# A change to a kernel

A Trainium2 kernel in Tile. Each change is traced through the code before it is run; then its result is given, and at the end why.

## The inputs

From the reference program:

~~~python
D_MODEL = 1024
BATCH = 1
SEQ = 1024
DEPTH = 1
N_META = 16
HEAD_DIM = 64
SWA_Q_HEADS = D_MODEL // (2 * HEAD_DIM)
SWA_KV_HEADS = max(SWA_Q_HEADS // 4, 1)
SWA_GROUP = SWA_Q_HEADS // SWA_KV_HEADS
FOX_HEADS = D_MODEL // (2 * HEAD_DIM)
SWA_Q_W = SWA_Q_HEADS * HEAD_DIM
SWA_KV_W = SWA_KV_HEADS * HEAD_DIM
FOX_W = FOX_HEADS * HEAD_DIM
D_MIX = SWA_Q_W + FOX_W
OFF_QA = SWA_Q_W
OFF_KA = OFF_QA + SWA_KV_W
OFF_VA = OFF_KA + SWA_KV_W
OFF_QB = OFF_VA + FOX_W
OFF_KB = OFF_QB + FOX_W
OFF_VB = OFF_KB + FOX_W
D_PROJ = OFF_VB + FOX_HEADS
WINDOW = 128
BLOCK = 128
N_BUCKETS = 32
MAX_DISTANCE = 128
D_FF = -(-8 * D_MODEL // (3 * 256)) * 256
EPS = 1e-6
NEG_INF = -1e30
kernel_name = "hymba_swa_sink_fox_t5bias_sandwich"
_drawn_inputs = setup_inputs
def setup_inputs(seed: int = 0) -> dict:
    key = jax.random.key(seed)
    ks = jax.random.split(key, 14)
    f32 = jnp.float32
    gain = lambda k: 1.0 + 0.05 * jax.random.normal(k, (DEPTH, D_MODEL), f32)
    return {
        "x": jax.random.normal(ks[0], (BATCH, SEQ, D_MODEL), f32),
        "meta_tokens": jax.random.normal(ks[1], (N_META, D_MODEL), f32),
        "rel_bias": 0.5 * jax.random.normal(ks[2], (N_BUCKETS, SWA_Q_HEADS), f32),
        "ln_pre_mix": gain(ks[3]),
        "ln_post_mix": gain(ks[4]),
        "ln_pre_ffn": gain(ks[5]),
        "ln_post_ffn": gain(ks[6]),
        "w_in": jax.random.normal(ks[7], (DEPTH, D_MODEL, D_PROJ), f32) * D_MODEL ** -0.5,
        "b_forget": jax.random.uniform(ks[8], (DEPTH, FOX_HEADS), f32, minval=1.0, maxval=5.0),
        "sinks": 0.5 * jax.random.normal(ks[9], (DEPTH, SWA_Q_HEADS), f32),
        "w_out": jax.random.normal(ks[10], (DEPTH, D_MIX, D_MODEL), f32) * D_MIX ** -0.5,
        "w_gate_up": jax.random.normal(ks[11], (DEPTH, D_MODEL, 2 * D_FF), f32) * D_MODEL ** -0.5,
        "w_down": jax.random.normal(ks[12], (DEPTH, D_FF, D_MODEL), f32) * D_FF ** -0.5,
    }
def setup_inputs(seed=0):
    import zlib
    import numpy as np
    out = dict(_drawn_inputs(seed))
    spreads = {}
    factors = {'sinks': 8.0}
    for name, (base, spread) in spreads.items():
        noise = np.random.default_rng([zlib.crc32(name.encode()), seed]).standard_normal(out[name].shape)
        drawn = base * np.exp(spread * noise) if base else spread * noise
        out[name] = __import__('jax').numpy.asarray(drawn.astype(out[name].dtype))
    for name, factor in factors.items():
        out[name] = (out[name] * factor).astype(out[name].dtype)
    return out
~~~

## The kernel

This version passes the check below. Parts that the changes do not touch are left out, as marked.

~~~python
import itertools
import math
from collections import deque
from contextlib import ExitStack
import numpy as np
import concourse.bass as bass
import concourse.tile as tile
from concourse import mybir
from concourse.masks import make_identity
from concourse._compat import with_exitstack
F32 = mybir.dt.float32
F32R = mybir.dt.float32r
# ... lines 13 to 16 left out
DRAM = bass.MemoryType.DRAM
P = 128
D = 1024
# ... lines 20 to 23 left out
NK = D // P
NT = SEQ // P
DFF = 2816
NF = DFF // P
NP = NF // 2
HALF = 512
# ... lines 30 to 83 left out
def hymba_kernel(ctx, tc, x, meta, rel_bias, g_pre_mix, g_post_mix, g_pre_ffn, g_post_ffn,
# ... lines 85 to 98 left out
    pe, act, dve, pool, sp = [Pinned(e, n) for e, n in (
        (nc.tensor, "pe"), (nc.scalar, "act"), (nc.vector, "dve"), (nc.gpsimd, "pool"), (nc.sync, "sp"))]
# ... lines 101 to 106 left out
    def split(src, hi, lo, hi_src=None):
        act.copy(hi, src if hi_src is None else hi_src)
        dve.tensor_tensor(lo, src, f(hi), op=ALU.subtract)
    def split_weights(src, hi, lo, n=1, lo_eng=None):
        m = src.shape[1] // n
        for i in range(n):
            c = slice(i * m, (i + 1) * m)
            pool.tensor_scalar(hi[:, c], src[:, c], 1.0, 1.0, op0=ALU.mult, op1=ALU.mult)
            (lo_eng or dve).tensor_tensor(lo[:, c], src[:, c], f(hi[:, c]), op=ALU.subtract)
    dram = ctx.enter_context(tc.tile_pool(name="dram", bufs=1, space=DRAM))
    cp = ctx.enter_context(tc.tile_pool(name="consts", bufs=1, side="left"))
    ws = ctx.enter_context(tc.tile_pool(name="wstage", bufs=1, side="right"))
    def raw_tile(name, shape=(P, NK, P)):
        return ws.tile(list(shape), F32, name=name, tag="raw", bufs=3)
# ... lines 121 to 128 left out
    bias_dram = dram.tile([8, P, VROW], F32, name="bias_dram")
    cum_dram = dram.tile([8, L], F32, name="cum_dram")
    mix_dram = dram.tile([D, SEQ], F32, name="mix_dram")
    h1_dram = dram.tile([SEQ, D], F32, name="h1_dram")
    act_dram = {n: [dram.tile([P, HALF], F32, name=f"act{n}_{i}") for i in range(NP)] for n in ("11", "12", "22", "1", "2", "3", "4")}
    down_dram = {n: [dram.tile([P, HALF], F32, name=f"down{n}_{i}") for i in range(NP)] for n in ("1", "2", "3", "4")}
    def rstd_of(ss, pl, name):
        v = pl.tile([P, 1], F32, name=name + "v", tag="rsv", bufs=4)
        r = pl.tile([P, 1], F32, name=name + "r", tag="rsr", bufs=4)
        pool.tensor_scalar(v, ss, 1.0 / D, EPS, op0=ALU.mult, op1=ALU.add)
# ... lines 139 to 155 left out
    def ps(tag, name, shape=(P, 512)):
        tag, n = {"S": ("X", 5), "T": ("X", 5), "O": ("O", 1), "G": ("G", 2)}[tag]
# ... lines 158 to 162 left out
    def load_in(later=False):
        c0 = w_order[len(w_ready)]
        raw = raw_tile(f"wi{c0}")
        sp.dma_start(raw, w_in[0, :, c0:c0 + P].rearrange("(k p) c -> p k c", p=P))
        if c0 == 640:
            both = ap_.tile([P, 2, NK, P], F32R, name="wva", tag="v", bufs=2)
            hi, lo = both[:, 0], both[:, 1]
# ... lines 170 to 173 left out
        if later:
            return (lambda: pool.tensor_scalar(hi, raw, 1.0, 1.0, op0=ALU.mult, op1=ALU.mult),
                    lambda eng: eng.tensor_tensor(lo, raw, f(hi), op=ALU.subtract))
# ... lines 177 to 183 left out
    def load_x(t, pl, tag, bufs=3):
# ... lines 185 to 213 left out
    for half in range(2):
        pb = ps("S", f"pgain{half}")
# ... lines 216 to 219 left out
    def split_bias():
# ... lines 221 to 224 left out
        dve.tensor_tensor(tabr[SEL_LO:], tabx[SEL_LO:], f(tabr[SEL_LO:]), op=ALU.subtract)
    def bias_vector(h, engines):
        vec = ap_.tile([P, VROW], F32, name=f"vec{h}", tag="qs", bufs=4)
        for s0, s1 in ((0, 336), (336, VL)):
            pb = ps("S", f"pb{h}{s0}")[:, :s1 - s0]
# ... lines 230 to 233 left out
    def norm_sums(t):
        n, xt = NM if t < 0 else P, xt_of[t]
        hn = ap_.tile([P, D], F32, name=f"hn{t}", tag="P", bufs=4)
# ... lines 237 to 240 left out
        pool.tensor_scalar(v[:n], ss[:n], 1.0 / D, EPS, op0=ALU.mult, op1=ALU.add)
# ... lines 242 to 260 left out
    def project(dst, w, c0, n):
        hi, lo = w
        for k in range(NK):
# ... lines 264 to 268 left out
            yield 3 * n * PE_NS
    def q_tiles(name):
        return [ap_.tile([P, SEQ], F32R, name=f"qs{name}{e}", tag="qs", bufs=4) for e in "eo"]
    def q_chunk(w, qs, c, name):
        g = ps("G", f"pq{name}{c}")
        yield from project(g, w, NM + c * 512, 512)
        cs = slice(c * 512, (c + 1) * 512)
        for e in range(2):
            h, l = slice(e * 64, e * 64 + 64), slice(64 - e * 64, 128 - e * 64)
            act.mul(qs[e][h, cs], g[h], 0.125)
            dve.scalar_tensor_tensor(qs[e][l, cs], g[h], 0.125, f(qs[e][h, cs]), op0=ALU.mult, op1=ALU.subtract)
    def v_chunk(w, vt, vm, i, name):
        c0, n = CHUNKS[i]
        g = ps("G", f"pv{name}{i}")
        yield from project(g[:, :n], w, c0, n)
        st = ap_.tile([P, 384], F32, name=f"vst{name}{i}", tag="vst", bufs=1)
        act.copy(st[:, :n], g[:, :n])
        def transposes():
            off = 0
            if i == 0:
# ... lines 289 to 291 left out
                for r in (0, 32):
                    act.copy(vm[r:r + NM, :, 0:64], src)
                    dve.tensor_tensor(vm[r:r + NM, :, 64:128], src, f(vm[0:NM, :, 0:64]), op=ALU.subtract)
# ... lines 295 to 304 left out
    def ka_chunk(w, i):
        c0, n = CHUNKS[i]
        g = ps("G", f"pka{i}")
        yield from project(g[:, :n], w, c0, n)
        for e in range(2):
# ... lines 310 to 312 left out
            if i == 0:
                m = g[h, 0:NM].unsqueeze(1).broadcast_to([64, NT, NM])
                act.copy(kda[e][h, :, 0:NM], m)
                dve.tensor_tensor(kla[e][h, :, 0:NM], m, f(kda[e][h, :, 0:NM]), op=ALU.subtract)
# ... lines 317 to 324 left out
    def run(g):
        for _ in g:
            pass
    ready_tiles = [0]
    def first_chunks():
        for i, tiles in enumerate((1, 4, 7)):
            yield tiles
            if i < 2:
                yield from v_chunk(wv, va, vma, i, "a")
            if i == 1:
                yield from q_chunk(wq, qs_of[0], 0, "a0")
            yield from ka_chunk(wk, i)
            if i == 2:
                yield from v_chunk(wv, va, vma, i, "a")
                yield from q_chunk(wq, qs_of[0], 1, "a0")
# ... lines 340 to 351 left out
    def warm_up(n):
        w = ps("S", f"warm{len(warm)}", (P, 4, P))
# ... lines 354 to 403 left out
    dve.tensor_tensor(wf[:, :, 8:16], wf_raw, f(wf[:, :, 0:8]), op=ALU.subtract)
# ... lines 405 to 407 left out
    def fill_step():
        while queue:
            label, g, held = queue[0]
            got = held.pop() if held else next(g, None)
            if got is None:
                queue.popleft()
                done.add(label)
# ... lines 415 to 433 left out
    def fill_q(c):
        if c >= 2:
            yield f"att{c - 2}"
        w = take_w(c * P)
        qs_of[c] = q_tiles(f"a{c}")
        for i in range(2):
            yield from q_chunk(w, qs_of[c], i, f"a{c}")
    def fill_gates():
        fT = ap_.tile([16, L], F32, name="fT", tag="cum", bufs=2)
        for i in range(3):
            c0, n = CHUNKS[i]
            g = ps("G", f"pf{i}")
            for k in range(NK):
                pe.matmul(g[0:16, :n], wf[:, k, :], hnh[:, k, c0:c0 + n], start=k == 0, stop=False)
                pe.matmul(g[0:16, :n], wf[:, k, :], hnl[:, k, c0:c0 + n], start=False, stop=k == NK - 1)
                yield 2 * n * PE_NS
# ... lines 450 to 452 left out
    def fill_gates2():
# ... lines 454 to 461 left out
        for r, t in ((slice(0, NM), slice(0, 1)), (slice(0, P), slice(1, 9))):
            dve.tensor_copy(z[r, t], tp[r, t, 0:8])
            dve.tensor_tensor(z[r, t], tp[r, t, 8:16], z[r, t], op=ALU.add)
        yield 9 * TR_NS
        dve.tensor_tensor(z, z, bfb.unsqueeze(1).broadcast_to([P, 9, 8]), op=ALU.add)
# ... lines 467 to 470 left out
        dve.tensor_scalar(w1, e1, 2.0, None, op0=ALU.add)
# ... lines 472 to 474 left out
        dve.tensor_scalar(a1, w2, 2.0 / 17, 2.0 / 15, op0=ALU.mult, op1=ALU.add)
        for d in (13, 11, 9, 7, 5, 3, 1):
            dve.tensor_tensor(a1, a1, w2, op=ALU.mult)
            dve.tensor_scalar(a1, a1, 2.0 / d, None, op0=ALU.add)
        dve.tensor_tensor(a1, a1, w1, op=ALU.mult)
        dve.tensor_scalar(z, z, 0.0, None, op0=ALU.max)
        dve.tensor_tensor(a1, a1, z, op=ALU.add)
        gate["a1"] = a1
    def fill_gates3():
        a1 = gate["a1"]
        spT = ap_.tile([8, L], F32, name="spT", tag="cum", bufs=2)
        for i, ts_ in enumerate(((0, 1, 2, 3), (4, 5, 6, 7), (8,))):
# ... lines 487 to 494 left out
            yield len(ts_) * TR_NS
        dve.tensor_tensor_scan(spT, spT, spT, 0.0, op0=ALU.add, op1=ALU.bypass)
# ... lines 497 to 499 left out
    def fill_v():
# ... lines 501 to 503 left out
        for i in range(3):
            yield from v_chunk(wv, vt, vm, i, "b0")
    def fill_pair(p):
        if p == 0:
            vt, vm = early_v
        else:
# ... lines 510 to 512 left out
            for i in range(3):
                yield from v_chunk(wv, vt, vm, i, f"b{p}")
                if i == 1:
                    yield f"att{p + 2}"
        wq = take_w(768 + p * P)
        qs = q_tiles(f"b{p}")
        yield from q_chunk(wq, qs, 0, f"b{p}")
# ... lines 520 to 522 left out
        yield "att1" if p == 0 else f"att{p + 3}e"
        for i in range(3):
            c0, n = CHUNKS[i]
            g = ps("G", f"pk{p}{i}")
            yield from project(g[:, :n], wk, c0, n)
            cs = slice(c0, c0 + n)
            for e in range(2):
                h, o = slice(e * 64, e * 64 + 64), slice(64 - e * 64, 128 - e * 64)
                act.copy(kd[e][h, cs], g[h, :n])
                dve.tensor_tensor(kl[e][h, cs], g[h, :n], f(kd[e][h, cs]), op=ALU.subtract)
# ... lines 533 to 535 left out
        yield from q_chunk(wq, qs, 1, f"b{p}")
        flush()
        ops_of[p] = vt, vm, qs, kd, kl
    def o_out(o, cols, half_shape, mix, mcols, e, name):
# ... lines 540 to 542 left out
        dve.tensor_tensor(mcols(mix, h), cols(o, h), tmp[h], op=ALU.add)
# ... lines 544 to 554 left out
        def __init__(self, cost, emit, after, gives=None, latency=0.0, before=None):
# ... lines 556 to 564 left out
    class Window:
# ... lines 566 to 573 left out
        def scores(self):
# ... lines 575 to 578 left out
            self.p = pt_ = ap_.tile([P, 4, BW], F32, name=f"P{c}{u}", tag="P", bufs=4)
            mx, ls, nm, es = [ap_.tile([P, 2, 2], F32, name=f"{x}{c}{u}", tag=x, bufs=4) for x in ("mx", "ls", "nm", "es")]
            nsb = nsink[:, 2 * c:2 * c + 2].unsqueeze(1).broadcast_to([P, 2, 2])
            def row(j, e):
                b = 2 * u + j
                c0, w = (0, WSLOT) if b == 0 else (WSLOT * (b - 1) + NM, BW)
                s = ps("S", f"s{c}{b}{e}")
# ... lines 586 to 588 left out
                dve.tensor_tensor_reduce(
                    out=pt_[:, 2 * j + e, BW - w:], in0=s[:, :w], in1=bt[:, e, BW:] if b == 0 else bt[:, e, 0:BW],
                    scale=1.0, scalar=NEG, op0=ALU.add, op1=ALU.max, accum_out=mx[:, j, e:e + 1])
# ... lines 592 to 597 left out
                if e == 1 and j == 1:
                    dve.tensor_tensor(es, nm, nsb, op=ALU.subtract)
                    act.activation(es, es, AF.Exp)
                    dve.tensor_tensor(ls, ls, es, op=ALU.add)
# ... lines 602 to 608 left out
        def outputs(self):
# ... lines 610 to 614 left out
            def t_meta():
# ... lines 616 to 620 left out
                dve.tensor_tensor(pm[32:32 + NM], tm, f(pm[0:NM]), op=ALU.subtract)
# ... lines 622 to 652 left out
    class Forget:
# ... lines 654 to 663 left out
        def scores(self):
# ... lines 665 to 671 left out
            def block(i):
# ... lines 673 to 686 left out
                def add_max(c0, c1, s, s0, bias):
                    dve.tensor_tensor_reduce(
                        out=st["p"][:, c0:c1], in0=s[:, c0 - s0:c1 - s0], in1=bias, scale=1.0, scalar=NEG,
                        op0=ALU.add, op1=ALU.max, accum_out=st["mx"][:, st["n"]:st["n"] + 1])
                    st["n"] += 1
                def chunk(c0, c1):
                    if c0 == 0:
                        begin()
                    s = ps("S", f"sf{name}{i}_{c0}")
# ... lines 696 to 717 left out
        def outputs(self):
# ... lines 719 to 726 left out
            def t_meta():
# ... lines 728 to 731 left out
                dve.tensor_tensor(pm[32:32 + NM, 0:256], tp[0:NM, 0:256], f(pm[0:NM, 0:256]), op=ALU.subtract)
# ... lines 733 to 797 left out
    def load_rows(w, r, pl, tag, bufs, name, eng=0):
        raw = raw_tile(f"r{name}", (P, D))
# ... lines 800 to 804 left out
    def down_parts(dst, acts, ws_, t, half):
# ... lines 806 to 808 left out
        for i, ((ah, al), (wh, wl)) in enumerate(zip(acts, ws_)):
# ... lines 810 to 812 left out
            if i % 2 and i < n - 1:
                yield
    def down(*a):
        for _ in down_parts(*a):
            pass
    def rows_to_y(name, acts, wos, tiles, first, cost):
        for t in tiles:
            for half in range(2):
# ... lines 821 to 823 left out
                if first:
                    act.copy(ys, g)
                else:
                    dve.tensor_tensor(ys, g, ys, op=ALU.add)
                yield cost
# ... lines 829 to 832 left out
        raw = raw_tile(f"r{name}", (P, D))
# ... lines 834 to 848 left out
    def load_out_3():
        w2 = load_wo(2)
        both = ap_.tile([P, 2, D], F32R, name="mab", tag="v", bufs=2)
        m2 = load_parts(mix_dram, 2, both[:, 0], both[:, 1], "ma2")
# ... lines 853 to 856 left out
        raw = raw_tile(f"mb{ch}{c}", (P, 512))
# ... lines 858 to 867 left out
    def post_norm(t):
        y = y_of[t]
        dve.scalar_tensor_tensor(y, y, r_of[t], gpost[0], op0=ALU.mult, op1=ALU.mult)
        dve.tensor_tensor(y, y, xt_of[t], op=ALU.add)
        sp.dma_start(h1_dram[t * P:(t + 1) * P, :], y)
    def early_norm(t):
        square_sum(t, "ry", junk[0])
        yield
        post_norm(t)
        yield
        square_sum(t, "rh", junk[0])
        yield
    junk = []
    def fox_and_norm(*a):
        norms = deque()
        for i, cost in enumerate(rows_to_y(*a)):
            yield cost
# ... lines 885 to 903 left out
            load_x(t, ws, "raw")
        junk.append(raw_tile("junk", (P, D)))
        return [m4, m5, m6, (mix7[0][:, 0], mix7[0][:, 1])]
    units = [Window(c, u) for c in range(4) for u in range(4)]
    for p in range(3):
        units += [Forget(p, e, j) for e in range(2) for j in range(4)]
    units += [Forget(3, e, j) for jj in (0, 2) for e in range(2) for j in (jj, jj + 1)]
    done.add("q0")
    enqueue("q1", fill_q(1))
    enqueue("gates1", fill_gates())
    enqueue("q2", fill_q(2))
    enqueue("gates2", fill_gates2())
    enqueue("v0", fill_v())
    enqueue("q3", fill_q(3))
    enqueue("gates", fill_gates3())
    for p in range(4):
        enqueue(f"p{p}", fill_pair(p))
    def begin_unit(un):
        if un.label == "p0":
            need("gates")
        need(un.label)
        un.prepare()
        return un.scores()
    pinned.add("pe")
    credit[0] = FILL_FIRST
    fill()
    play([], begin_unit(units[0]), FILL_RATE0)
    for i, un in enumerate(units):
        nxt = begin_unit(units[i + 1]) if i + 1 < len(units) else []
        if isinstance(un, Forget) and (un.p, un.e, un.j) == (2, 1, 2):
            out_a = load_out_1(0)
        if yp is None and "p3" in done:
            hn_st.close()
            wap, wa_st = open_pool("wo", "right")
            yp, y_st = open_pool("y", "right")
            y_of.extend(yp.tile([P, D], F32, name=f"y{t}") for t in range(NT))
            ma, wa = load_out_2()
            enqueue("A", rows_to_y("pya", out_a[0] + ma, out_a[1] + wa, range(NT), True, 6 * 512 * PE_NS))
            mb, wb = load_out_3()
            mc, wc = load_out_1(3)
            enqueue("B", rows_to_y("pyb", mb + mc, wb + wc, range(NT), False, 6 * 512 * PE_NS))
        play(un.outputs(), nxt, un.rate())
        if isinstance(un, Window):
            if un.u == 3:
                done.add(f"att{un.c}")
        elif un.p < 3:
            if un.j == 3:
                done.add(f"att{un.p + 4}" + ("" if un.e else "e"))
        elif (un.e, un.j) == (1, 1):
            m0 = load_out_fox()
            enqueue("C", rows_to_y("pyc", m0[2:], wos_b[2:], range(4), False, 6 * 512 * PE_NS))
            enqueue("D", fox_and_norm("pyd", m0[:2], wos_b[:2], range(4), False, 6 * 512 * PE_NS))
    need("D")
    pinned.clear()
    psA.close()
    att_st.close()
    gup, gu_st = open_pool("gu", "left")
    h2p, h2_st = open_pool("hn2", "left")
    b_op = {n: [h2p.tile([P, 4, HALF], F32R, name=f"b{n}{x}") for x in "hl"] for n in ("11", "21", "22")}
    t3l = h2p.tile([P, 4, HALF], F32R, name="bt3l")
    snp, snap_st = open_pool("snap", "left")
    bp, b_st = open_pool("bst", "left")
    gfb = bp.tile([P, D], F32, name="gfb", tag="gfb", bufs=1)
    sp.dma_start(gfb, g_pre_ffn[0].partition_broadcast(P))
    psB_st = ExitStack()
    psB = psB_st.enter_context(tc.tile_pool(name="psB", bufs=1, space=PSUM, reuse_waits="tile"))
    def half_out(t, half):
        g = psB.tile([P, 512], F32, name=f"pz{t}{half}", tag="G", bufs=6)
        yield from down_parts(g, mh, wos_b, t - 4, half)
        ys = y_of[t][:, half * 512:half * 512 + 512]
        yield lambda: dve.tensor_tensor(ys, g, ys, op=ALU.add)
    for t in range(2, NT, 2):
        pair = h2p.tile([P, 2, D], F32, name=f"xt{t}", tag="late", bufs=3)
        for i in range(2):
            xt_of[t + i] = pair[:, i]
            sp.dma_start(xt_of[t + i], x[0, (t + i) * P:(t + i + 1) * P, :])
    def second_norm(t):
        y = y_of[t]
        dve.scalar_tensor_tensor(y, y, r_of[t], gfb, op0=ALU.mult, op1=ALU.mult)
    def halves(t):
# ... lines 984 to 996 stand in the diff
        for j in range(4):
            pe.transpose(tp[:, j, :], src[:, j * P:(j + 1) * P], ident)
        cs = slice(t % 4 * P, (t % 4 + 1) * P)
        hi, lo = [x[:, :, cs] for x in b_op[n]]
# ... lines 1001 to 1007 stand in the diff
        if home == "o":
            o_n[0] += 1
            if o_n[0] % 4 == 0:
                return mix71.rearrange("p a (k c) -> p a k c", k=4)
            return opp.tile([P, 2, 4, P], F32R, name=name, tag="op", bufs=3)
        pl, tag = (gup, "gu") if home == "g" else (ws, "whl")
        return pl.tile([P, 2, 4, P], F32R, name=name, tag=tag, bufs=4)
    def load_gu(f_, x):
        raw = raw_tile(f"wg{'gu'[x]}{f_}")
        c0 = x * DFF + f_ * P
        sp.dma_start(raw, w_gate_up[0, :, c0:c0 + P].rearrange("(k p) c -> p k c", p=P))
        return raw
    a_op = {}
    def split_op(f_, n, src, eng=None):
        o = a_op[f_, n] = op_tile(f"a{n}_{f_}")
        if eng is pool:
            pool.tensor_scalar(o[:, 0], src, 1.0, 1.0, op0=ALU.mult, op1=ALU.mult)
        else:
            act.copy(o[:, 0], src)
        dve.tensor_tensor(o[:, 1], src, f(o[:, 0]), op=ALU.subtract)
    def prepare_gate(f_, eng):
        raw = load_gu(f_, 0)
        def parts():
            for n, k in (("11", 0), ("12", 4)):
                split_op(f_, n, raw[:, k:k + 4], eng)
                yield
        return parts()
    def combos(f_, homes):
        g, u = load_gu(f_, 0), load_gu(f_, 1)
        a11, a12, a21, a22 = g[:, 0:4], g[:, 4:8], u[:, 0:4], u[:, 4:8]
        c1, c2 = [homes(f"cw{f_}{i}") for i in range(2)]
        s1, s2, s3, s4 = c1[:, 0], c1[:, 1], c2[:, 0], c2[:, 1]
        blocks_of[f_] = {"11": a11, "12": a12, "22": a22, "s1": s1, "s2": s2, "s3": s3, "s4": s4}
        def first():
            pool.tensor_tensor(s1, a21, a22, op=ALU.add)
            pool.tensor_tensor(s2, s1, a11, op=ALU.subtract)
        def second():
            pool.tensor_tensor(s3, a11, a21, op=ALU.subtract)
            pool.tensor_tensor(s4, a12, s2, op=ALU.subtract)
        return first, second
    blocks_of = {}
    def cw_tile(name):
        return fp.tile([P, 2, 4, P], F32, name=name, tag="cw", bufs=2)
    def split_block(f_, n):
        split_op(f_, n, blocks_of[f_][n])
    def product(dst, f_, an, bn, fresh, last, part=None):
        (bh, bl), a = b_op[bn], a_op[f_, an]
        for k in range(4) if part is None else range(2 * part, 2 * part + 2):
            pe.matmul(dst, a[:, 0, k], bh[:, k], start=fresh and k == 0, stop=False, skip_group_check=True)
            pe.matmul(dst, a[:, 0, k], bl[:, k], start=False, stop=False, skip_group_check=True)
            pe.matmul(dst, a[:, 1, k], bh[:, k], start=False, stop=last and k == 3, skip_group_check=True)
# ... lines 1059 to 1066 stand in the diff
            for part in range(2):
                product(b, f_, an, bn, True, i == 3, part)
                if part == 0:
                    yield None
# ... lines 1071 to 1081 stand in the diff
                yield from half_out(t, half)
        for f_ in SNAP + tuple(f_ for f_ in range(N_AHEAD) if f_ not in SNAP):
            yield from first_products(f_)
    work = blocks()
    follow = []
    def unit(n=1):
        for _ in range(n):
            got = next(work, None)
            for x in follow:
                x()
            follow[:] = [got] if got else []
    def first_sum(t):
        if 2 <= t < NT:
# ... lines 1095 to 1101 stand in the diff
            square_sum(n + 1, "rh", junk[0])
        unit(2)
        second_norm(n)
        if n:
            transposes(halves(n - 1)[0], "11", n - 1)
        unit()
        if n:
            transposes(halves(n - 1)[1], "21", n - 1)
        unit()
        post_norm(n + 2)
        first_sum(n + 3)
        if gate:
            run(gate)
    third = {}
    for n in range(4, 10):
        gate = prepare_gate(preps[n], act) if n in preps else None
        if n < 7:
            square_sum(n + 1, "rh", junk[0])
        if n == 6:
            b_op["t2"], b_op["t4"] = [[wap.tile([P, 4, HALF], F32R, name=f"bt{i}{x}", tag="wo", bufs=4) for x in "hl"]
                                      for i in (2, 4)]
            t1h, t1l, t3h = [h2p.tile([P, 4, HALF], F32R, name=f"b{x}", tag="late", bufs=3) for x in ("t1h", "t1l", "t3h")]
            b_op["t1"], b_op["t3"] = (t1h, t1l), (t3h, t3l)
        if n >= 6:
            late = rows_of[n - 2]
            transposes(late["t3"], "t3", n - 2, third[n - 2])
        if n < NT:
            second_norm(n)
        if 5 <= n < 9:
            first, second, third[n - 1] = combine_rows(n - 1)
            first()
        if n == 4:
            transposes(halves(3)[0], "11", 3)
        unit()
        if n >= 6:
            transposes(late["t1"], "t1", n - 2, (lambda: post_norm(n + 2)) if n + 2 < NT else lambda: None)
        elif n == 5:
            transposes(halves(4)[1], "22", 4, lambda: post_norm(7))
        else:
            post_norm(6)
        unit()
        if n == 4:
            transposes(halves(3)[1], "21", 3)
        elif 6 <= n < 9:
            transposes(halves(n - 1)[1], "22", n - 1)
        first_sum(n + 3)
        if 5 <= n < 9:
            second()
        if n == 7:
            early = iter((raw_tile("cw00", (P, 2, 4, P)), bp.tile([P, 2, 4, P], F32, name="cw01", tag="gfb", bufs=1)))
            pending = combos(0, lambda name: next(early))
            pending[0]()
        elif n == 8:
            pending[1]()
# ... lines 1156 to 1165 stand in the diff
    for n in ("s1", "s2", "s4", "s3", "22"):
        split_block(0, n)
    b_st.close()
    y_st.close()
    fp, f_st = open_pool("ffn", "right")
    opp, op_st = open_pool("op", "left")
    s_of, p5_of = {}, {}
    def s_tile(f_, c):
        s_of[f_, c] = fp.tile([P, HALF], F32, name=f"s{f_}{c}", tag="s", bufs=6)
        return s_of[f_, c]
    def after(f_, n):
        b1, b2, b3 = [banks.get((f_, i)) for i in (1, 2, 3)]
        p1 = p1_of.get(f_)
        def read(to, b):
            if p1 is None:
                act.copy(to, b)
            else:
                dve.tensor_tensor(to, b, p1, op=ALU.add)
        if n == 1:
            act.copy(s_tile(f_, 0), b1)
        elif n == 5:
            p5_of[f_] = fp.tile([P, HALF], F32, name=f"p5_{f_}", tag="p5", bufs=2)
            read(p5_of[f_], b2)
        elif n == 6:
            read(s_tile(f_, 1), b1)
        elif n in (2, 3):
            s = s_of[f_, n - 2]
            dve.tensor_tensor(s, b3 if n == 2 else b2, s, op=ALU.add)
            act.activation(s, s, AF.Silu)
        elif n == 7:
            dve.tensor_tensor(p5_of[f_], b1, p5_of[f_], op=ALU.add)
        else:
            if p1 is not None:
                dve.tensor_tensor(p1, b1, p1, op=ALU.add)
            dve.tensor_tensor(s_of[f_, 0], b1 if p1 is None else p1, s_of[f_, 0], op=ALU.mult)
            dve.tensor_tensor(s_of[f_, 1], p5_of[f_], s_of[f_, 1], op=ALU.mult)
    recipe = {1: (1, "11", "11", True, False), 5: (2, "s1", "t1", True, False), 6: (1, "s2", "t2", False, False),
              2: (3, "12", "21", True, True), 7: (1, "s3", "t3", False, False), 3: (2, "s4", "22", False, True),
              4: (1, "22", "t4", False, True)}
    def multiply(f_, n, beside=lambda: None):
        i, an, bn, fresh, last = recipe[n]
        if n == 6 and f_ in SNAP:
            banks[f_, 1], fresh = bank(f"q4_{f_}"), True
        if (f_, i) not in banks:
            banks[f_, i] = bank(f"q{i}_{f_}", "T" if i == 2 and f_ < 2 else "G")
        product(banks[f_, i], f_, an, bn, fresh, last)
        if f_ >= N_AHEAD:
            beside()
        after(f_, n)
        if f_ < N_AHEAD:
            beside()
    def combined(name, tag, op, a, b):
        r = fp.tile([P, HALF], F32, name=name, tag=tag, bufs=2)
        pool.tensor_tensor(r, a, b, op=op)
        return r
    def store_acts(i):
        a11, a21, a12, a22 = [s_of[2 * i + j, c] for j in range(2) for c in range(2)]
        for n, x in (("11", a11), ("12", a12), ("22", a22)):
            sp.dma_start(act_dram[n][i], x)
        s1 = combined(f"s1_{i}", "S", ALU.add, a21, a22)
        sp.dma_start(act_dram["1"][i], s1)
        s2 = combined(f"s2_{i}", "S", ALU.subtract, s1, a11)
        sp.dma_start(act_dram["2"][i], s2)
        pool.tensor_tensor(a21, a11, a21, op=ALU.subtract)
        sp.dma_start(act_dram["3"][i], a21)
        s4 = combined(f"s4_{i}", "S", ALU.subtract, a12, s2)
        sp.dma_start(act_dram["4"][i], s4)
    def store_down(i):
        r = fp.tile([P, 2, 2, HALF], F32, name=f"rd{i}", tag="rd", bufs=1)
        sp.dma_start(r, w_down[0, 2 * i * P:2 * (i + 1) * P, :].rearrange("(j p) (h c) -> p j h c", p=P, h=2))
        (b11, b12), (b21, b22) = [[r[:, j, h] for h in range(2)] for j in range(2)]
        pool.tensor_tensor(b22, b22, b12, op=ALU.subtract)
        pool.tensor_tensor(b12, b12, b11, op=ALU.subtract)
        pool.tensor_tensor(b11, b22, b11, op=ALU.add)
        pool.tensor_tensor(b21, b21, b11, op=ALU.subtract)
        for n, x in (("1", b12), ("2", b11), ("3", b22), ("4", b21)):
            sp.dma_start(down_dram[n][i], x)
    def block(j, h):
        return [w_down[0, (2 * i + j) * P:(2 * i + j + 1) * P, h * HALF:(h + 1) * HALF] for i in range(NP)]
    prods = [(act_dram["11"], block(0, 0), "X", True), (act_dram["1"], down_dram["1"], "Y", True),
             (act_dram["2"], down_dram["2"], "X", False), (act_dram["4"], block(1, 1), "Y", False),
             (act_dram["3"], down_dram["3"], "X", False), (act_dram["12"], block(1, 0), "Y", True),
             (act_dram["22"], down_dram["4"], "X", False)]
    steps = [(q, i) for q in range(len(prods)) for i in range(NP)]
    n_last = len(steps) - NP
    raw_of, parts_of = {}, {}
    def load(n):
        q, i = steps[n]
        raw_of[n] = r = raw_tile(f"rab{n}", (P, 2, HALF)) if n < 3 else sp_.tile([P, 2, HALF], F32, name=f"rab{n}", tag="r", bufs=4)
        for k, src in enumerate(prods[q][:2]):
            sp.dma_start(r[:, k], src[i])
    def split_step(n):
        r = raw_of.pop(n)
        parts_of[n] = []
        for k in range(2):
            if n < n_last:
                pl, tag = (gup, "gu") if n % 4 < 2 else (ws, "whl")
                hl = pl.tile([P, 2, HALF], F32R, name=f"hl{n}{k}", tag=tag, bufs=4)
            else:
                hl = last.tile([P, 2, HALF], F32R, name=f"hl{n}{k}")
            act.copy(hl[:, 0], r[:, k])
            dve.tensor_tensor(hl[:, 1], r[:, k], f(hl[:, 0]), op=ALU.subtract)
            parts_of[n].append(hl)
    held = None
# ... lines 1270 to 1275 stand in the diff
        if f_ + 1 < NF:
            first, second = pending
            parts = [lambda n=n: split_block(f_ + 1, n) for n in names]
            if len(order) < len(names):
                s2, s3 = parts[1:3], parts[3:5]
                parts = [parts[0], lambda: [c() for c in s2], lambda: [c() for c in s3]] + parts[5:]
            s0, s1 = parts[0:2]
            parts[0] = lambda: (first(), s0())
            parts[1] = lambda: (second(), s1())
        parts = iter(parts)
        for i, n in enumerate(order):
            if n == 4 and ahead:
                held = f_
                next(parts, lambda: None)()
                continue
            if i == 0 and ahead:
                if f_ in SNAP:
                    s_of[f_, 0] = early_of[f_]
                    act.activation(early_of[f_], early_of[f_], AF.Silu)
                else:
                    after(f_, 1)
                    after(f_, 2)
            multiply(f_, n, next(parts, lambda: None))
            if i == 0 and held is not None and held != f_:
                multiply(held, 4)
                held = None
        if f_ + 2 < NF:
            pending = combos(f_ + 2, cw_tile)
        j = f_ - 1
        if j > 0 and j % 2:
            store_acts(j // 2)
            store_down(j // 2)
    store_down(NP - 1)
    store_acts(NP - 1)
    pinned.difference_update(("pe", "act", "dve", "pool"))
    op_st.close()
    snap_st.close()
    h2_st.close()
    f_st.close()
    wa_st.close()
    psB_st.close()
    psC = ctx.enter_context(tc.tile_pool(name="psC", bufs=1, space=PSUM, reuse_waits="tile"))
    rows, rows_st = open_pool("rows", "left")
    last, last_st = open_pool("last", "left")
    sp_, s_st = open_pool("stage", "right")
    y = [rows.tile([P, D], F32, name=f"ff{t}") for t in range(NT)]
    gpost2 = rows.tile([P, D], F32, name="gpost2")
    X = [psC.tile([P, HALF], F32, name=f"px{i}", tag="X0" if i < 2 else "X1", bufs=2) for i in range(2)]
    Y = [psC.tile([P, HALF], F32, name=f"py{i}", tag="Y", bufs=4) for i in range(4)]
    X += [psC.tile([P, HALF], F32, name=f"px{i}", tag="X1", bufs=2) for i in range(2, 4)]
    def products(n, tiles):
        q, i = steps[n]
        a, b = parts_of[n]
        banks, fresh = {"X": X, "Y": Y}[prods[q][2]], prods[q][3]
        for t in tiles:
            ts_ = slice(t * P, (t + 1) * P)
            for k, (ah, bh) in enumerate(((0, 0), (0, 1), (1, 0))):
                pe.matmul(banks[t], a[:, ah, ts_], b[:, bh], start=fresh and i == 0 and k == 0,
                          stop=i == NP - 1 and k == 2, skip_group_check=True)
    def half(t, h):
        return y[t][:, h * HALF:(h + 1) * HALF]
    sums, h1_of = {}, {}
    def half_sum(t, h, src):
        if t not in sums:
            sums[t] = rows.tile([P, 2], F32, name=f"sf{t}")
        junk = rows.tile([P, HALF], F32, name=f"jk{t}{h}", tag="jk", bufs=2)
        act.activation(junk, src, AF.Square, accum_out=sums[t][:, h:h + 1])
        dve.tensor_tensor(half(t, h), src, gpost2[:, h * HALF:(h + 1) * HALF], op=ALU.mult)
    def load_h1(t):
        h1_of[t] = raw_tile(f"h1{t}", (P, D))
        sp.dma_start(h1_of[t], h1_dram[t * P:(t + 1) * P, :])
    def last_norm(t):
        sa = rows.tile([P, 1], F32, name=f"sa{t}")
        dve.tensor_tensor(sa, sums[t][:, 0:1], sums[t][:, 1:2], op=ALU.add)
        r = rstd_of(sa, ws, f"rf{t}")
        for h in range(2):
            hs = slice(h * HALF, (h + 1) * HALF)
            dve.scalar_tensor_tensor(half(t, h), half(t, h), r, h1_of[t][:, hs], op0=ALU.mult, op1=ALU.add)
            sp.dma_start(out[0, t * P:(t + 1) * P, hs], half(t, h))
    def product_done(q):
        for t in range(4):
# ... lines 1357 to 1362 left out
            elif q == 3:
                dve.tensor_tensor(half(t, 1), Y[t], half(t, 1), op=ALU.add)
                half_sum(t, 1, half(t, 1))
            elif q == 4:
                dve.tensor_tensor(half(t + 4, 1), X[t], half(t + 4, 1), op=ALU.add)
                half_sum(t + 4, 1, half(t + 4, 1))
            elif q == 5:
                if t == 3:
                    load_h1(t)
                dve.tensor_tensor(half(t, 0), Y[t], half(t, 0), op=ALU.add)
# ... lines 1373 to 1376 left out
    early = n_last
    for n in range(n_last):
# ... lines 1379 to 1388 left out
        if n >= NP and n % 5 == 0 and early < len(steps):
            load(early)
            split_step(early)
            early += 1
# ... lines 1393 to 1396 left out
    while early < len(steps):
        load(early)
        split_step(early)
        early += 1
# ... lines 1401 to 1413 left out
def kernel(**inputs):
# ... lines 1415 to 1422 left out
    for i, (shape, dtype) in enumerate(_OUTS):
# ... lines 1424 to 1429 left out
~~~

## The check

Each version is built for the chip and then run in the instruction-level simulator with its race detector on. The run must end, and the outputs must be finite and agree with the reference within bounds. A version can fail by a data race, a semaphore race, a deadlock, NaN or inf, wrong values, a read of memory that it has not written, or a refusal by the build. The simulator fills memory that was never written with NaN and refuses most reads of bytes that still belong to an earlier tile. Tile gives a tile its slot at its first write; tiles of one tag take their slots in the order in which the code first writes them, while other ready work may be reordered; a deadlock over slots is found when the kernel is built.

## Change 1, to the kernel above

~~~diff
--- before.py
+++ after.py
@@ -984,13 +984,13 @@
         return y_of[t][:, 0:HALF], y_of[t][:, HALF:]
     def combine_rows(t):
         (b11, b21), (b12, b22) = halves(t - 4), halves(t)
-        t3, t1, t2, t4 = c = [bp.tile([P, HALF], F32, name=f"c{n}_{t}", tag="cb", bufs=6) for n in (3, 1, 2, 4)]
-        rows_of[t] = dict(zip(("t3", "t1", "t2", "t4"), c))
+        t3, t1 = [bp.tile([P, HALF], F32, name=f"c{n}_{t}", tag="cb", bufs=4) for n in (3, 1)]
+        rows_of[t] = {"t3": t3, "t1": t1, "t2": b11, "t4": b21}
         def first():
             pool.tensor_tensor(t3, b22, b12, op=ALU.subtract)
             pool.tensor_tensor(t1, b12, b11, op=ALU.subtract)
-        return (first, lambda: pool.tensor_tensor(t2, t3, b11, op=ALU.add),
-                lambda: dve.tensor_tensor(t4, b21, t2, op=ALU.subtract))
+        return (first, lambda: pool.tensor_tensor(b11, t3, b11, op=ALU.add),
+                lambda: dve.tensor_tensor(b21, b21, b11, op=ALU.subtract))
     rows_of = {}
     def transposes(src, n, t, between=lambda: None):
         tp = psB.tile([P, 4, P], F32, name=f"tz{n}{t}", tag="T", bufs=2)
@@ -1001,7 +1001,7 @@
         act.copy(hi, tp)
         between()
         dve.tensor_tensor(lo, tp, f(hi), op=ALU.subtract)
-    op_homes = iter("gggg" + "wwww" + "gg" + "ggwww" + "oooow" + "ggggo" + "wwwwo" + "ggggo" + ("wwwwooo" + "ggggooo") * NF)
+    op_homes = iter("gggg" + "wwww" + "gggg" + "wwwwg" + "oooog" + "wwwwo" + "ggggo" + "wwwwo" + "ggggo" + ("wwwwooo" + "ggggooo") * NF)
     o_n = [0]
     def op_tile(name):
         home = next(op_homes)
@@ -1059,8 +1059,19 @@
     def bank(name, tag="G"):
         return psB.tile([P, HALF], F32, name=name, tag=tag, bufs=6 if tag == "G" else 2)
     banks = {}
-    N_AHEAD, SNAP = 5, (3, 4)
+    N_AHEAD, SNAP = 6, (3, 4, 5)
     p1_of, early_of = {}, {}
+    snap_dram = dram.tile([P, 2, HALF], F32, name="snap_dram")
+    def keep(f_, b):
+        dve.tensor_tensor(early_of[f_], b, p1_of[f_], op=ALU.add)
+        if f_ == 5:
+            for i, x in enumerate((p1_of[f_], early_of[f_])):
+                sp.dma_start(snap_dram[:, i], x)
+    def bring_back(f_):
+        early_of[f_] = s_tile(f_, 0)
+        p1_of[f_] = fp.tile([P, HALF], F32, name=f"p1_{f_}", tag="s", bufs=6)
+        for i, x in enumerate((p1_of[f_], early_of[f_])):
+            sp.dma_start(x, snap_dram[:, i])
     def first_products(f_):
         for i, (an, bn) in ((1, ("11", "11")), (3, ("12", "21"))):
             banks[f_, i] = b = bank(f"q{i}_{f_}")
@@ -1071,11 +1082,11 @@
             if f_ not in SNAP:
                 yield lambda: None
             elif i == 1:
-                both = snp.tile([P, 2, HALF], F32, name=f"early{f_}")
+                both = (snp if f_ < 5 else bp).tile([P, 2, HALF], F32, name=f"early{f_}")
                 p1_of[f_], early_of[f_] = both[:, 0], both[:, 1]
                 yield lambda f_=f_, b=b: act.copy(p1_of[f_], b)
             else:
-                yield lambda f_=f_, b=b: dve.tensor_tensor(early_of[f_], b, p1_of[f_], op=ALU.add)
+                yield lambda f_=f_, b=b: keep(f_, b)
     def blocks():
         for t in range(4, 8):
             for half in range(2):
@@ -1095,7 +1106,7 @@
             square_sum(t, "ry", junk[0])
     pinned.update(PINB)
     first_sum(2)
-    preps = {0: 3, 1: 4, 4: 0, 5: 1, 6: 2}
+    preps = {0: 3, 1: 4, 4: 5, 5: 0, 6: 1, 7: 2}
     for n in range(4):
         gate = prepare_gate(preps[n], act) if n in preps else None
         if n:
@@ -1156,10 +1167,11 @@
         unit()
         if n >= 6:
             transposes(late["t2"], "t2", n - 2)
-        if n >= 7:
+        if n >= 6:
             unit()
-        if n >= 6:
             transposes(late["t4"], "t4", n - 2)
+        if 7 <= n < 9:
+            unit()
         if gate:
             run(gate)
     unit(20)
@@ -1270,6 +1282,8 @@
     pending = combos(1, cw_tile)
     for f_ in range(NF):
         ahead = f_ < N_AHEAD
+        if f_ == 4:
+            bring_back(5)
         order = (5, 6, 3, 7, 4) if ahead else (1, 5, 6, 2, 7, 3, 4)
         names = ("s1", "s2", "s4", "s3", "22") if f_ + 1 < N_AHEAD else ("11", "s1", "s2", "12", "s3", "s4", "22")
         parts = [lambda: [load(n) for n in range(3)]] + [lambda: None] + [lambda n=n: split_step(n) for n in range(3)]
~~~

### Trace

1. Hunks in order.
 - `combine_rows`: tag "cb" goes from 6 to 4 slots. `t2` and `t4` become in-place results in `y_of[t-4]`, left and right halves.
 - `op_homes`: a new home order for the split weight tiles ("gu" 4 slots, "whl" 4, "op" 3 plus `mix71`).
 - `N_AHEAD` 6, `SNAP` (3,4,5). New `snap_dram`, `keep`, `bring_back` (two tiles of tag "s", 6 slots).
 - `first_products`: the snapshot of 5 lives in `bp`.
 - `preps`: 5 is prepared at n=4, and 0, 1, 2 at n=5, 6, 7.
 - The loop over n gains units. `bring_back(5)` runs at f_=4.

2. In-place combination. Does anything still need the old `y_of[0..3]`? "11" is transposed for rows 0..2 at n=1..3 and for row 3 at n=4. The last "21" is `transposes(halves(3)[1], "21", 3)` at n=4. `combine_rows(4)` first runs at n=5. `t1 = b12 - b11` is in `first()`, before `second()` overwrites b11. Then b21 - b11 uses the new b11, which equals the old t4 = b21 - t2. `post_norm` stored h1 before `second_norm` changed y. The values agree, and Tile orders the pool, DVE and PE accesses by tile.

3. Tag "cb": t3 and t1 for t=4 are written at n=5 and read for the last time at n=6 (t3 by its transposes, t1 by its own). t=5 takes slots 3 and 4 at n=6, and t=6 reuses slots 1 and 2 at n=7. Four slots suffice.

4. Space. In `bp`, two [P,512] F32 slots (4096 bytes) leave, and early5 of 2·512·4 = 4096 bytes comes in. The change is zero. "s" stays at 6 slots.

5. Unit counts. n=0..3 give 16 units. If `down_parts` yields once per half (its length is in left-out lines), these cover the 16 of `half_out`, a part the change does not alter. n=4..9 then give 3, 3, 4, 5, 5, 4 = 24, and six blocks of four yields need 24. So 3 runs in units 17-20, 4 in 21-24, 5 in 25-28, 0 in 29-32, 1 in 33-36, 2 in 37-40. The first "12"·"21" is unit 19, the third of n=4, after the "21" transposes of row 3. `unit(20)` drains any remainder.

6. Are the gate operands ready? 5 is split at the end of n=4 and used at n=6. 0 is split at n=5 and used at n=7. 1 is split at n=6 and used at n=8, and 2 at n=7 and used at n=9. Block 1 takes the "gu" slots of 3, free after unit 20. Block 2 takes those of 4, free after unit 24 at n=6.

7. Raw slots at n=7, where a deadlock seems possible. `load_gu(2,0)` takes one of 3 slots. `combos(0)` loads two more, and `pending[0]()` writes cw00, a fourth raw tile, before `run(gate)` reads block 2's raw. Junk is free: its last use is `square_sum(7)` at n=6. Block 1's raw is free after n=6. So the pool write of cw00 waits for block 2's raw, which is read by `act.copy` and a DVE subtract. Do those two wait for the stalled pool? Between them on ACT, DVE and PE stand the t2 and t4 transposes of row 5, whose pool `second()` ran at n=6, units 29-31, and `keep(5)`. None reads a result of the stalled pool op. `combine_rows(6)`'s `second()` precedes it. Engines have separate streams, so the split proceeds and frees the slot: a stall, no cycle.

8. Homes by hand. 3 and 4: gggg. 5 and 0: wwww. 1 and 2: gggg.
 - Block 0's five: wwww reuse 5 and 0 (units done), g reuses 1's "11".
 - Block 1's: oooo (the fourth is `mix71`), g reuses 1's "12".
 - 2: wwww over block 0's sums, o.
 - 3 during f_=2: its four g take 2's two, then block 0's "22" (multiplied at f_=1, i=0), then block 1's "22" (multiplied at f_=2, i=0, while this split comes at i=3).
 - 4: wwww over 2's. 5: gggg over 3's.
 - 6: wwww over 4's, with o tiles 9-11 reusing the slots of tiles 5-7, the "22" of 2, 3 and 4. The last was multiplied at f_=5, i=0.
 - 7: tile 12 is `mix71` again, held by 5's "22" until f_=6, i=0, and rewritten at i=4.

 Names per block are 5 through f_=4 and 7 from f_=5, as the string has.

9. Last trip. Parity flips, so block 21 sits in "gu". `split_step(0)` comes after product i=2 and needs two "gu" slots: "11" and "s1" finished at i=0 and 1. `split_step(1)`, after i=3, takes those of "s2" and "12". `split_step(2)` takes "whl", left by block 20. No wait reaches a later product.

10. Snapshot. `keep(5)` runs at unit 29: early = b3 + p1, then two DMAs out of `bp` into `snap_dram`. `bring_back` reads both back in the same order, p1 from index 0 and early from 1. The Trainium skill states that a DMA reading what an earlier one wrote must wait for its completion; both accesses name the tracked DRAM tile, so Tile emits that wait. `b_st.close()` likewise follows the tracked reads. `keep` has one PSUM input, legal on DVE.

11. Tag "s". Blocks 0, 1, 2 take six slots. (3,1) takes block 0's first, freed by `store_acts(0)` at the end of f_=2. At f_=4 p1_5, s(5,0) and s(4,1) take the other three freed slots. `store_acts(1)` frees three for s(5,1), s(6,0) and s(6,1). s(7,0) takes p1_5's, free after the held product at f_=6, i=0, and s(7,1) one freed by `store_acts(2)`. No shortage.

12. PSUM. Blocks 0..2 hold six G banks when the lookahead ends, as many as "G" has. 5 releases both its banks through the copy and `keep`. `q2_0` uses "T". At f_=5 `multiply` opens a fresh `q4_5`, and p1 supplies the saved first product to n=5, 6 and 4. Early equals b1 + b3, what the Silu wants.

13. Weighing. No step ended in a fault. The riskiest places are the fourth raw tile at n=7, closed by `split_op` running on ACT and DVE with `prepare_gate(preps[n], act)`, and the DRAM round trip, closed by the shared tile `snap_dram`. The forecast is a pass, with a slot deadlock as the remaining doubt.

Verdict before the run: it passes the check (chance of passing: 82 in 100).

### Result

The version passed the check. It also gave the right result on a Trainium2 chip.

## Why change 1 passed

A near version deadlocked:

~~~text
DeadlockException: Deadlock detected!
Tile rd2_8052 (needed by I-8053, InstDMACopy from kernel.py::94) is waiting for a slot of tag 'rd' of pool 'ffn' (bufs=1); all of that tag's slots are held by rd1_7779.
Tile s2_1_7771 (needed by I-7772, InstTensorTensor from kernel.py::94) is waiting for a slot of tag 'S' of pool 'ffn' (bufs=2); all of that tag's slots are held by p1_5_7665, s1_1_7768.
Tile wgu7_7889 (needed by I-7890, InstDMACopy from kernel.py::94) is waiting for a slot of tag 'raw' of pool 'wstage' (bufs=3); all of that tag's slots are held by wgg6_7759, wgg7_7887, wgu6_7761.
[cut]
~~~

From that version to this one:

~~~diff
--- before.py
+++ after.py
@@ -1070,5 +1070,5 @@
     def bring_back(f_):
         early_of[f_] = s_tile(f_, 0)
-        p1_of[f_] = fp.tile([P, HALF], F32, name=f"p1_{f_}", tag="S", bufs=2)
+        p1_of[f_] = fp.tile([P, HALF], F32, name=f"p1_{f_}", tag="s", bufs=6)
         for i, x in enumerate((p1_of[f_], early_of[f_])):
             sp.dma_start(x, snap_dram[:, i])
~~~

The sharpest risk is the slot for `p1_5`, which lives from `bring_back(5)` at f_=4 to `after(5, 4)`, issued at f_=6 after `multiply(6, 1)`.

`store_acts(1)` runs between, at the end of f_=4, and needs two "S" slots at once because `s2_1` reads `s1_1`. In the near version the message shows `s2_1` waiting while `p1_5` and `s1_1` hold both. Pool is pinned, so behind it stand `store_down(1)` (hence `rd2` behind `rd1`) and `first()` of `combos(6)` (hence `wgu7` behind `wgg6` and `wgu6`). The likely way round, read from the code: block 6's "s1" split waits for that `first()`, ACT and DVE stop there, and the last use of `p1_5` never comes.

Here `tag="s", bufs=6` leaves "S" to `combined`. In "s", block 2 has two tiles, block 3 one, and `p1_5`, s(5,0) and s(4,1) make six. `store_acts(1)` then frees three, for s(5,1), s(6,0) and s(6,1); none waits for `p1_5`. s(7,0) comes after its release.

The rule, from the message and the code: where no other slot of the tag can come free, a tile waiting for a slot must not stand, on an in-order engine, ahead of the holder's last use or of work that this use waits for.

The trace in hindsight. The forecast was right. Step 11 decided it: its count of six "s" slots, with `p1_5` among them and three freed by `store_acts(1)`, agrees with the code. Step 13 ranks the raw tile at n=7 and the `snap_dram` round trip as riskiest; the near version's run shows that the choice of tag for `p1_5` was a closer one. The pass settles the slot doubts of steps 7, 8 and 11 for the build. Step 5 rested on the length `n` in `down_parts`, which is in left-out lines, and said so.

To carry over. When a change parks a long-lived tile in a rotating tag, list every tile of that tag first written before the parked tile's last use, and check that enough slots remain for tiles needed together on an in-order engine.
